# A change to a kernel

A Trainium2 kernel in raw Bass. Each change is traced through the code before it is run; then its result is given, and at the end why.

## The inputs

From the reference program:

~~~python
D_MODEL = 1024
BATCH = 1
SEQ = 512
DEPTH = 1
MIX_WIDTH = D_MODEL
CONV_WIDTH = MIX_WIDTH // 2
CONV_GROUPS = 8
CONV_K = 3
RET_WIDTH = MIX_WIDTH - CONV_WIDTH
RET_HEADS = 4
RET_HEAD_DIM = RET_WIDTH // RET_HEADS
RET_CHUNK = 128
ROPE_BASE = 10000.0
D_FF = 4 * D_MODEL
NORM_EPS = 1e-6
IN_COLS = 3 * CONV_WIDTH + 4 * RET_WIDTH
HEAD_DIM = 64
N_FOX_HEADS = 8
N_DSA_HEADS = 8
N_IDX_HEADS = 4
IDX_DIM = 64
TOPK_MAX = 256
Q_BLOCK = 128
N_BUCKETS = 32
MAX_DISTANCE = 128
D_FF_2 = 4 * D_MODEL
EPS = 1e-6
FOX_W = N_FOX_HEADS * HEAD_DIM
DSA_W = N_DSA_HEADS * HEAD_DIM
SPLIT_SIZES = [
    FOX_W, FOX_W, FOX_W,
    N_FOX_HEADS,
    DSA_W, DSA_W, DSA_W,
    N_IDX_HEADS * IDX_DIM,
    IDX_DIM,
    N_IDX_HEADS,
    D_MODEL, D_MODEL,
]
D_IN = int(sum(SPLIT_SIZES))
SPLIT_POINTS = [int(v) for v in np.cumsum(SPLIT_SIZES)[:-1]]
_drawn_inputs = setup_inputs
def setup_inputs(seed=0):
    out = dict(first_inputs(seed))
    for name, value in second_inputs(seed + 1).items():
        if name != "x":
            out[name + "_2"] = value
    return out
def setup_inputs(seed=0):
    import zlib
    import numpy as np
    out = dict(_drawn_inputs(seed))
    spreads = {}
    factors = {'ret_norm_g': 2.887,
     'g_norm1_2': 5.156,
     'b_forget_2': 7.234,
     'g_norm2_2': 3.928,
     'g_final_2': 2.906}
    for name, (base, spread) in spreads.items():
        noise = np.random.default_rng([zlib.crc32(name.encode()), seed]).standard_normal(out[name].shape)
        drawn = base * np.exp(spread * noise) if base else spread * noise
        out[name] = __import__('jax').numpy.asarray(drawn.astype(out[name].dtype))
    for name, factor in factors.items():
        out[name] = (out[name] * factor).astype(out[name].dtype)
    return out
~~~

## The kernel

This version passes the check below. Parts that the changes do not touch are left out, as marked.

~~~python
from contextlib import ExitStack
import concourse.bass as bass
import numpy as np
from concourse import mybir
F32 = mybir.dt.float32
F32R = mybir.dt.float32r
BF16 = mybir.dt.bfloat16
ALU = mybir.AluOpType
ACT = mybir.ActivationFunctionType
P = 128
T = 512
NT = T // P
D = 1024
KC = D // P
QW = D // 2
NQ = QW // P
DFF = 4 * D
NF = DFF // D
HEADS = 8
HD = 64
# ... lines 21 to 25 left out
BUCKETS = 32
NREL = T + P
MASKED = -3.0e38
TAKEN = -3.4e38
SA, SB, TR, OU = 4, 5, 6, 7
# ... lines 31 to 41 left out
VAT = {}
# ... lines 43 to 46 left out
NVEC = _n
# ... lines 48 to 56 left out
TAT = {}
_n = 0
for _name, _cols in TABS:
    TAT[_name] = _n
    _n += _cols
NTAB = _n
SMALL = TAT["onehot"]
# ... lines 64 to 98 left out
    def __init__(self, before, n, k, dmas=()):
# ... lines 100 to 105 left out
    def turn(self, s, i):
        return self.base[s] + i
    def landed(self, s, i):
        return self.raws[s] + 16 * self.dmas[s] * (i + 1)
def build(nc, tab, x, norm1_g, w_in, conv_w, conv_norm_g, ret_norm_g, w_out, norm2_g, w_up, w_down,
# ... lines 111 to 121 left out
    st_idx = Stage(st_mlp, 1, 3, [1, 1, 3])
# ... lines 123 to 131 left out
    bias_rows = nc.dram_tensor("bias_rows", [HEADS, P, NREL], F32).ap()
# ... lines 133 to 135 left out
    with ctx:
        def sb(name, shape, dt=F32, where=ctx):
            return where.enter_context(nc.sbuf_tensor(name, shape, dt))
        sems = {}
        def sem(name):
            if name not in sems:
                sems[name] = ctx.enter_context(nc.semaphore(name))
            return sems[name]
# ... lines 144 to 150 left out
        scores.close()
# ... lines 152 to 154 left out
        small = sb("small", [P, SMALL])
        ident = small[:, TAT["ident"]:TAT["ident"] + P]
        group64 = small[:, TAT["group64"]:TAT["group64"] + P]
        identb, causalb = sb("identb", [P, P], BF16), sb("causalb", [P, P], BF16)
        ones = sb("ones", [P, P])
        ones_r, group_r = sb("ones_r", [P, P], F32R), sb("group_r", [P, P], F32R)
        epsc, spare = sb("epsc", [P, 1]), sb("spare", [P, 1])
        vec = sb("vec", [P, NVEC])
# ... lines 163 to 166 left out
        bfor = sb("bfor", [HEADS, 1])
# ... lines 168 to 170 left out
        odd = ExitStack()
        probt_odd = sb("probt_odd", [P, TURNED], where=odd)
        prob_evens = sb("prob_evens", [P, 2, KEYROW], where=odd)
        odd.close()
        nt = sb("nt", [P, 3, T])
        nsq = sb("nsq", [P, 2, T])
        nrs = sb("nrs", [P, T])
# ... lines 178 to 186 stand in the diff
        start.close()
        acc = sb("acc", [P, 6 * D], where=one)
        mix = ExitStack()
        rope = sb("rope", [P, 2, T], where=mix)
        cosr, sinr = rope[:, 0, :], rope[:, 1, :]
        ccs = sb("ccs", [P, T], where=mix)
# ... lines 193 to 200 stand in the diff
        turned_done = ExitStack()
        sq_hi = sb("sq_hi", [P, T], F32R, where=turned_done)
        sb("sg_kept", [P, T], where=turned_done)
        sq_lo = sb("sq_lo", [P, T], F32R, where=turned_done)
        turned_done.close()
        osb, sg, silu = sb("osb", [P, T], where=mix), sb("sg", [P, T], where=mix), sb("silu", [P, T], where=mix)
        prod, ycv = sb("prod", [P, T + 2], where=mix), sb("ycv", [P, T], where=mix)
        r1 = sb("r1", [P, T], where=mix)
        r1sq = qf
# ... lines 210 to 215 stand in the diff
        vtoks = sb("vtoks", [P, 2, NT, QW], where=merge)
        q_up, q_dn = sb("q_up", [P, 4, T], F32R, where=merge), sb("q_dn", [P, 4, T], F32R, where=merge)
        merge.close()
        m_hi, m_lo = sb("m_hi", [P, KC, T], F32R, where=two), sb("m_lo", [P, KC, T], F32R, where=two)
        keys_done = ExitStack()
        gates = sb("gates", [P, 4, T], where=keys_done)
        keys_done.close()
        merged = ExitStack()
# ... lines 224 to 226 left out
        merged.close()
# ... lines 228 to 230 left out
        index = ExitStack()
        qi, ki = sb("qi", [P, 2, T], where=index), sb("ki", [P, T], where=index)
        fw = sb("fw", [P, T], where=index)
        index.close()
# ... lines 235 to 237 left out
        two.close()
        last = ExitStack()
        xrow = sb("xrow", [P, NT, D], where=last)
        otok = sb("otok", [P, NT, D], where=last)
        last.close()
        ps = ctx.enter_context(nc.psum_tensor("ps", [P, 8, T], F32))
# ... lines 244 to 247 left out
        bank_free = [sem(f"bank_free{s}") for s in range(SLOTS)]
        def turned(dst, i):
            return bass.AP(dst[:].tensor, dst[:].offset + i * P, [dst[:].ap[0], [KEYROW, i + 1], [1, P]])
# ... lines 251 to 254 left out
        def _(sp):
# ... lines 256 to 267 left out
                             x[0].rearrange("(i p) c -> p i c", p=P)[:, :, c * D // NT:(c + 1) * D // NT]
                             ).then_inc(sem(f"x_in{c}"), 16)
# ... lines 270 to 287 stand in the diff
                             ).then_inc(done, 16)
            x_load(0)
# ... lines 290 to 294 left out
            for name, n in VECS[1:]:
# ... lines 296 to 299 left out
                    src = src.rearrange("a (j p) -> (a j) p", p=P)
                else:
# ... lines 302 to 319 stand in the diff
            def ada_load(q, d, i, b):
                sp.wait_ge(sem(f"ada_used{b}"), q * 4 + 2 * d + i + 1)
# ... lines 322 to 335 stand in the diff
                        load(st_mlp, s, q * 4 + i, (whole, cols(w_up, q * D + i * 4 * P + s * P)))
                        if s == 0:
                            ada_load(q, 0, i, 1)
                        if s == 2:
                            ada_load(q, i, 1 - i, 0)
                for i in range(2):
                    for s in range(4):
                        src = w_down.rearrange("(q k p) n -> q p k n", q=NF, p=P)[
                            ds(q, 1), :, :, ds(i * 4 * P + s * P, P)].rearrange("q p k n -> p (q k) n")
                        load(st_mlp, s, q * 4 + 2 + i, (whole, src))
                        if s == 0:
# ... lines 347 to 355 stand in the diff
            load(st_idx, 1, 0, (whole, cols(w_in_2, W2_QI + P)))
            load(st_idx, 2, 0, (lambda d: d[:, :, 0:HD], cols(w_in_2, W2_KI, HD)),
                 (lambda d: d[:, :, HD:HD + HEADS], cols(w_in_2, W2_F, HEADS)),
                 (lambda d: d[:, :, HD + 32:HD + 32 + IDX_HEADS], cols(w_in_2, W2_WI, IDX_HEADS)))
# ... lines 360 to 365 left out
                load(st_att, 0, g, (whole, cols(w_in_2, at_q + g % NQ * P)))
                load(st_att, 1, g, (whole, cols(w_in_2, at_k + g % NQ * P)))
# ... lines 368 to 373 stand in the diff
                else:
                    src = bass.AP(bias_rows.tensor, P - 1 + 2 * (p - NQ) * P * NREL,
                                  [[NREL - 1, P], [P * NREL, 2], [1, T]])
                sp.dma_start(dst, src).then_inc(sem("tab_in"), 16)
            value_loads(0, W2_FV)
# ... lines 379 to 385 stand in the diff
            sp.wait_ge(sem("ada_ready"), 3)
            sp.dma_start(gate_vec.rearrange("(m p) -> p m", p=P), ada[:, 5 * KC:6 * KC], allow_slow_non_contiguous=True
# ... lines 388 to 398 left out
            with sp.Fori(0, KC // 4) as i:
# ... lines 400 to 403 left out
            for dst, src in ((gate_row, gate_vec), (gfin_row, g_final_2)):
                sp.dma_start(dst[:], bass.AP(src.tensor, src.offset, [[0, P], [1, D]])).then_inc(sem("rows_in"), 16)
            with sp.Fori(0, NF) as q:
                with sp.Fori(0, 2) as i:
                    for s in range(4):
                        load(st_mlp2, s, q * 4 + i, (whole, cols(w_mlp1_2, q * D + i * 4 * P + s * P)))
                with sp.Fori(0, 2) as r:
                    for s in range(4):
                        src = w_mlp2_2.rearrange("(q k p) n -> q p k n", q=NF, p=P)[
# ... lines 413 to 423 left out
        def _(pool):
            for s in range(1, SLOTS):
                pool.sem_inc(lo_ready[s], 1)
            pool.memset(ones[:], 1.0).then_inc(sem("const"), 1)
# ... lines 428 to 452 left out
        def _(pe):
            def unit(st, s, i, r_hi, r_lo, chunk_ready=None, part=(0, KC), cols=P, ks=range(KC), bank=None,
                     opens=True, closes=True):
# ... lines 456 to 468 left out
                if closes:
                    last.then_inc(used[s], 1)
            def square_sum(name, between=None):
                pe.wait_ge(sem("total"), sums_before(name) + KC)
                pe.matmul(ps[:, SA, :], ones[:], nt[:, 2, :], start=True, stop=False)
                if between:
                    between()
# ... lines 476 to 490 stand in the diff
                    last = pe.matmul(ps[:, TR, 2 * i:2 * i + 2], nsq[:, (KC - 1) % 2, i * P:(i + 1) * P], gones[:],
                                     start=False, stop=(i == NT - 1))
                last.then_inc(sem("norm_sum"), 1)
            def roots_turned(half):
                bank, src, done = ((SA, nrs, "norm_rinv"), (3, nsq[:, 0, :], "rinv_f"))[half]
                for i in range(NT):
                    t = slice(i * P, (i + 1) * P)
                    pe.wait_ge(sem("roots_spread"), NT * (1 + half) + i + 1)
                    last = pe.transpose(ps[:, bank, t], src[:, t], ident)
                last.then_inc(sem(done), 1)
            def two_units(st, i, r_hi, r_lo, chunk_ready, ks=range(KC), part=(0, KC), lag=0):
                for step in range(part[0], part[1] + lag):
                    for s in range(2):
                        n = step - lag * s
                        if part[0] <= n < part[1]:
                            unit(st, s, i, r_hi, r_lo, chunk_ready if s == 0 else None, part=(n, n + 1), ks=ks,
                                 opens=(n == 0), closes=(n == KC - 1))
            for s in range(SLOTS):
                pe.sem_inc(used[s], 1)
            def turn_in(i, m):
                return pe.transpose(ps[:, SA + m % 4, i * P:(i + 1) * P], xtok[:, i, m * P:(m + 1) * P], ident)
            pe.wait_ge(sem("const"), 1)
            for _ in range(9):
                pe.matmul(ps[:, NT - 1, 0:P], ones[:], ones[:], start=True, stop=True)
            pe.wait_ge(sem("gain_in"), 32)
            pe.transpose(ps[:, KC - 1, 0:KC], vrow[0:KC, :], ident[0:KC, 0:KC]).then_inc(sem("gain_turned"), 1)
            def turn_chunks(c):
                pe.wait_ge(sem(f"x_in{c}"), 16)
                for m in (2 * c, 2 * c + 1):
# ... lines 520 to 523 left out
                    for i in range(NT):
                        last = turn_in(i, m)
# ... lines 526 to 536 stand in the diff
                    t = slice(b * P, (b + 1) * P)
                    last = pe.matmul(ps[:, SA, t], kf[:, t], qf[:, t], start=True, stop=True)
                last.then_inc(sem("ret_s"), 1)
                for b in range(NT - 1):
                    last = pe.transpose(ps[:, SB, b * P:(b + 1) * P], kf[:, b * P:(b + 1) * P], ident)
                last.then_inc(sem("ret_s"), 1)
            def ret_states(p):
# ... lines 544 to 546 left out
                for b in range(NT - 1):
                    last = pe.matmul(ps[:, TR, b * P:(b + 1) * P], ktok[:, b * P:(b + 1) * P], vtok[:, b, ds(p * P, P)],
                                     start=True, stop=True)
                last.then_inc(sem("ret_o"), 1)
            def ret_out(p):
                pe.wait_ge(sem("sdec_ready"), NT * p + NT)
                for i in range(NT):
                    t = slice(i * P, (i + 1) * P)
                    last = pe.matmul(ps[:, OU, t], sdec[:, t], vtok[:, i, ds(p * P, P)], start=True, stop=(i == 0))
                    if i > 0:
                        last = pe.matmul(ps[:, OU, t], qf[:, t], state[:, i - 1, :], start=False, stop=True)
                last.then_inc(sem("ret_o"), 1)
            def unit_and_out(st, j, p):
                unit(st, 0, j, u_hi, u_lo, part=(0, 3), closes=False)
                ret_states(p)
                unit(st, 0, j, u_hi, u_lo, part=(3, KC - 1), opens=False, closes=False)
# ... lines 563 to 614 left out
            unit(st_ret, 0, 0, u_hi, u_lo, part=(0, 2), closes=False)
            pe.wait_ge(sem("x_ready"), KC)
            pe.wait_ge(sem("roots_spread"), NT)
            for i in range(NT):
# ... lines 619 to 628 stand in the diff
                ret(j, j - 1)
            def conv_sum(p):
                pe.wait_ge(sem("csq_ready"), p + 1)
                if p == NQ - 1:
                    pe.matmul(ps[:, SB, :], group64, nsq[:, 1, :], start=True, stop=True
# ... lines 634 to 636 left out
                pe.matmul(ps[:, SB, :], group_r[:], sq_hi[:], start=True, stop=False)
                pe.matmul(ps[:, SB, :], group_r[:], sq_lo[:], start=False, stop=True).then_inc(sem("conv_sum"), 1)
# ... lines 639 to 641 left out
            for j, cut in ((1, 5), (2, 3), (3, 0)):
                unit(st_conv, 0, j, u_hi, u_lo)
                unit(st_conv, 1, j, u_hi, u_lo)
                if cut:
                    unit(st_conv, 2, j, u_hi, u_lo, part=(0, cut), closes=False)
# ... lines 647 to 687 left out
            with pe.Fori(0, 2) as i:
                mlp_down(st_mlp, "mlp", 0, i)
            mlp_parts(st_mlp, "mlp", "n2", 1, NF - 1)
            with pe.Fori(0, 2) as i:
                mlp_up(st_mlp, "n2", NF - 1, i)
            mlp_down(st_mlp, "mlp", NF - 1, 0)
            def ada_rows(n, at, opens=True, closes=True):
                for g in range(4):
                    j = 4 * n + g
                    last = pe.matmul(ps[32 * g:32 * g + 32, SB, :], pick[:, 32 - at:64 - at], acc[:, j * QW:(j + 1) * QW],
                                     start=opens, stop=closes)
                if closes:
                    last.then_inc(sem("ada_sum"), 1)
            def ada_turned(half):
                pe.wait_ge(sem("arow_ready"), half + 1)
                for b in range(4):
                    last = pe.transpose(ps[:, (OU, SB)[half], b * P:(b + 1) * P], adaw[:, half, b * P:(b + 1) * P], ident)
# ... lines 705 to 707 left out
            ada_rows(0, 0)
            for s in range(4):
                unit(st_mlp, s, NF * 4 - 1, y_hi, y_lo)
# ... lines 711 to 720 stand in the diff
                for k in range(KC):
                    c = slice(k * P, (k + 1) * P)
# ... lines 723 to 733 left out
                    pe.matmul(ps[:, OU, :], w_hi[:, 2, c], u_hi[:, k, :], start=(k == 0), stop=False)
# ... lines 735 to 740 left out
                for k in range(KC):
                    pe.matmul(ps[:, OU, :], w_hi[:, 2, k * P:(k + 1) * P], u_lo[:, k, :], start=False, stop=False)
                pe.wait_ge(lo_ready[2], st.turn(2, 0) + 1)
                for k in range(KC):
                    last = pe.matmul(ps[:, OU, :], w_lo[:, 2, k * P:(k + 1) * P], u_hi[:, k, :], start=False, stop=(k == KC - 1))
# ... lines 746 to 770 left out
            def idx_scores(n):
# ... lines 772 to 777 left out
                pe.matmul(ps[:, SA + n % 2, 0:(i + 1) * P], qi[b:b + HD, h // 2, i * P:(i + 1) * P],
                          ki[b:b + HD, 0:(i + 1) * P], start=True, stop=True).then_inc(sem("idx_s"), 1)
# ... lines 780 to 803 left out
            def pv(p, i):
# ... lines 805 to 808 left out
                for j in range(i + 1):
                    for hh in range(2):
                        b = HD * hh
                        at = j * KEYROW + i * P
                        last = pe.matmul(ps[b:b + HD, OU, i * P:(i + 1) * P],
                                         vtoks[:, p // NQ, j, p % NQ * P + b:p % NQ * P + b + HD],
                                         probts[hh][:, at:at + P], start=(j == 0), stop=(j == i))
                last.then_inc(sem("att_o"), 1)
            def pairs(st, s, i):
                def one(k0):
                    return lambda: unit(st, s, i, u_hi, u_lo, part=(k0, k0 + 2), opens=(k0 == 0), closes=(k0 + 2 == KC))
                return [one(k0) for k0 in range(0, KC, 2)]
            def value_slot(r, s, between=None):
# ... lines 822 to 832 left out
                if s < SLOTS - 1:
                    for kk in range(2):
# ... lines 835 to 840 stand in the diff
                        if between:
                            between()
                else:
                    for i in range(NT):
                        block(0, i)
                        block(1, i).then_inc((sem("values"), used[s])[i == NT - 1], 1)
                        if between and i == 1:
                            between()
            n = 0
            def two_scores():
                nonlocal n
                for _ in range(2):
# ... lines 853 to 862 left out
            for _ in range(KC + LOOK - 2):
# ... lines 864 to 1001 left out
        def _(act):
            def cast(st, s, i):
# ... lines 1004 to 1008 left out
                act.activation(w_hi[:, s, :], raw[:, s, :], ACT.Copy).then_inc(hi_ready[s], 1)
# ... lines 1010 to 1022 left out
            def row_copy(n, bank, i, c):
                act.wait_ge(sem("x_turned"), KC + n + 1)
                act.activation(xrow[:, i, c * QW:(c + 1) * QW], ps[:, bank, :], ACT.Copy).then_inc(sem("xrow_ready"), 1)
            def ada_row_copy(half):
                act.wait_ge(sem("ada_sum"), 2 * half + 1)
                act.activation(adaw[:, half, 0:QW], ps[:, SB, :], ACT.Copy).then_inc(sem("arow_ready"), 1)
            def norm(name, shift):
                if name == "n3":
                    act.wait_ge(sem("both_sums"), 2)
                    act.activation(rinv[:, 0:NT], mneg[:, 0:NT], ACT.Sqrt).then_inc(sem("norm_root"), 1)
                    act.wait_ge(sem("both_sums"), 3)
                    act.activation(rinv[:, NT:2 * NT], mneg[:, NT:2 * NT], ACT.Sqrt).then_inc(sem("norm_root"), 1)
                    act.wait_ge(sem("both_sums"), 5)
                    act.wait_ge(sem("const"), 2)
                    for i in range(NT):
                        act.activation(nsq[:, 0, i * P:(i + 1) * P], ones[:], ACT.Copy, scale=rinv[:, NT + i:NT + i + 1]
                                       ).then_inc(sem("roots_spread"), 1)
                else:
                    row_copy(0, SB, 0, 0)
                    act.wait_ge(sem("norm_sum"), NORMS.index(name))
                    act.activation(nrs[:], ps[:, SA, :], ACT.Sqrt, bias=epsc[:, 0:1], scale=1.0 / D
                                   ).then_inc(sem("norm_root"), 1)
                    for m in range(KC):
                        if m == 0:
                            row_copy(1, TR, 1, 0)
                        act.wait_ge(sem("norm_t"), KC * SHIFTED.index(name) + m + 1)
                        act.activation(u_hi[:, m, :], xg[:, m, :], ACT.Copy).then_inc(sem("norm_hi"), 1)
                        if 2 <= m <= 4:
                            row_copy(m, (OU, 2, 3)[m - 2], (2, 0, 1)[m - 2], (0, 1, 1)[m - 2])
                    return
                for m in range(KC):
                    act.wait_ge(sem("norm_t"), KC * SHIFTED.index(name) + m + 1)
                    act.activation(u_hi[:, m, :], nt[:, m % 3, :], ACT.Identity,
# ... lines 1056 to 1061 stand in the diff
            act.dma_start(vrow[0:KC, :], norm1_g.rearrange("(j p) -> j p", p=P)).then_inc(sem("gain_in"), 16)
            act.dma_start(small[:, P:SMALL], tab[:, P:SMALL]).then_inc(sem("small_in"), 16)
            act.wait_ge(sem("const"), 2)
            fetch_sqrt()
            def first_half(half):
                c = slice(half * QW, (half + 1) * QW)
                act.wait_ge(*((sem("w_first"), 16) if half == 0 else (raw_ready[0], 16)))
                act.activation(w_hi[:, 0, c], raw[:, 0, c], ACT.Copy).then_inc(hi_ready[0], 1)
            def value_evac(st, r, i0=0, i1=NT):
                for i in range(i0, i1):
# ... lines 1072 to 1075 left out
                    if st is st_rv:
                        act.activation(vtok[:, i, :], ps[:, i, :], ACT.Copy, scale=rootc[:, i:i + 1]).then_inc(bank_free[i], 1)
                    else:
                        act.activation(vtoks[:, r - 1, i, :], ps[:, i, :], ACT.Copy).then_inc(bank_free[i], 1)
            first_half(0)
            act.wait_ge(sem("gain_ready"), 1)
            for m in range(KC):
                act.wait_ge(sem("x_turned"), m + 1)
                act.activation(u_hi[:, m, :], ps[:, SA + m % 4, :], ACT.Copy,
                               scale=vec[:, VAT["norm1_g"] + m:VAT["norm1_g"] + m + 1]).then_inc(sem("norm_hi"), 1)
# ... lines 1086 to 1097 left out
            act.activation(rootc[:], rootc[:], ACT.Sqrt, bias=epsc[:, 0:1], scale=1.0 / D
# ... lines 1099 to 1101 left out
            value_evac(st_rv, 0, 0, 2)
            cast(st_ret, 2, 0)
# ... lines 1104 to 1114 stand in the diff
                act.activation(ktok[:], ps[:, SB, 0:KEYROW], ACT.Copy, scale=onward[:, ds(p, 1)]
                               ).then_inc(sem("ktok_ready"), 1)
            def osq(p):
                act.wait_ge(sem("ret_o"), 2 * p + 2)
                for i in range(NT):
                    t = slice(i * P, (i + 1) * P)
                    act.activation(nsq[:, 0, t], ps[:, OU, t], ACT.Square, scale=outward[:, ds(p, 1)], accum_out=rowsum[:, i:i + 1]
                                   ).then_inc(sem("ret_sq"), 1)
            def ret_root(p):
                act.wait_ge(sem("ret_sq"), NT * p + NT)
                act.activation(rinv[:, 0:NT], rowsum[:, 0:NT], ACT.Sqrt, bias=epsc[:, 0:1], scale=1.0 / P
                               ).then_inc(sem("ret_root"), 1)
            def ret_hi(p):
                act.wait_ge(sem("ret_y"), p + 1)
                act.activation(y_hi[:, ds(NQ + p, 1), :], nt[:, 1:2, :], ACT.Copy).then_inc(sem("ret_hi"), 1)
# ... lines 1130 to 1157 left out
            def conv_hi(p):
                act.wait_ge(sem("conv_t"), p + 1)
                act.activation(y_hi[:, ds(p, 1), :], nt[:, 0:1, :], ACT.Copy).then_inc(sem("conv_hi"), 1)
# ... lines 1161 to 1178 left out
            for i in range(KC // 4):
                for s in range(4):
# ... lines 1181 to 1184 left out
                    act.wait_ge(sem("vec_ready"), 1)
                    act.activation(u_hi[:, ds(i * 4 + s, 1), :], xres[:, ds(i * 4 + s, 1), :], ACT.Copy,
                                   scale=vec[:, ds(VAT["norm2_g"] + i * 4 + s, 1)]).then_inc(sem("norm_hi"), 1)
                    square("n2", i * 4 + s, "x_mixed", 0, s)
            def mlp(st, name, next_norm):
# ... lines 1190 to 1234 left out
                def sum_rounded(s):
                    if s == 1:
                        act.activation(sq_hi[:], nt[:, 2, :], ACT.Copy).then_inc(sem("sum_hi"), 1)
# ... lines 1238 to 1268 left out
            act.activation(rfin[:], ps[:, 3, :], ACT.Copy).then_inc(sem("root_f"), 1)
            for s in range(2):
                ahead(st_idx, s + 1, 0)
            for s in range(2):
                act.wait_ge(used[s], st_idx.turn(s, 0) + 1)
                act.activation(qi[:, s, P:T], ps[:, s, P:T], ACT.Copy).then_inc(bank_free[s], 1)
            act.wait_ge(used[2], st_idx.turn(2, 0) + 1)
            act.activation(fw[0:HD, :], ps[HD:P, OU, :], ACT.Copy).then_inc(sem("fw_ready"), 1)
            act.activation(ki[0:HD, :], ps[0:HD, OU, :], ACT.Copy).then_inc(sem("ki_ready"), 1)
            act.activation(ki[HD:P, :], ps[0:HD, OU, :], ACT.Copy).then_inc(sem("ki_ready"), 1)
# ... lines 1279 to 1281 left out
            for s in range(3):
                act.wait_ge(bank_free[s], st_idx.turn(s, 0) + 1)
                act.sem_inc(sem("qi_ready"), 1)
            act.wait_ge(sem("fgate_abs"), 1)
            act.activation(nt[0:HEADS, 1, :], nt[0:HEADS, 1, :], ACT.Exp, scale=-1.0).then_inc(sem("fgate_act"), 1)
# ... lines 1287 to 1289 left out
            def relu(n):
                i = n // IDX_HEADS + 1
                act.wait_ge(sem("idx_s"), n + 1)
                act.activation(ps[:, SA + n % 2, 0:(i + 1) * P], ps[:, SA + n % 2, 0:(i + 1) * P], ACT.Relu,
                               scale=HD ** -0.5).then_inc(sem("relu_ready"), 1)
            def q_hi(g, dup):
                at = 2 * (g % 2)
                if not dup:
                    act.wait_ge(used[0], st_att.turn(0, g) + 1)
                    act.activation(q_up[0:HD, at, :], ps[0:HD, 0, :], ACT.Copy).then_inc(sem("q_hi"), 1)
                    act.activation(q_up[HD:P, at + 1, :], ps[HD:P, 0, :], ACT.Copy).then_inc(sem("q_hi"), 1)
                else:
                    act.activation(q_up[HD:P, at, :], ps[0:HD, 0, :], ACT.Copy).then_inc(sem("q_hi"), 1)
                    act.activation(q_up[0:HD, at + 1, :], ps[HD:P, 0, :], ACT.Copy).then_inc(sem("q_hi"), 1)
            def k_hi(g):
                at = 2 * (g % 2)
                act.wait_ge(used[1], st_att.turn(1, g) + 1)
                act.activation(k_both[0:HD, at, :], ps[0:HD, 1, :], ACT.Copy).then_inc(sem("k_hi"), 1)
                act.activation(k_both[HD:P, at + 1, :], ps[HD:P, 1, :], ACT.Copy).then_inc(sem("k_hi"), 1)
            def exps(p, n):
                act.wait_ge(sem("att_logit"), 8 * p + n + 1)
                act.activation(prob(n), prob(n), ACT.Exp, bias=mneg[:, n:n + 1], scale=-1.0,
                               accum_out=rowsum[:, n:n + 1]).then_inc(sem("att_exp"), 1)
            def turned_last(p):
                act.wait_ge(sem("att_t"), 8 * p + 7)
                wait(act, sem("att_o"), NT * p)
                act.activation(turned(probt_even, NT - 1), ps[:, TURNS[0], :].rearrange("p (j t) -> p j t", t=P), ACT.Copy
                               ).then_inc(sem("probt_ready0"), 1)
            def turned_odd(p, i):
# ... lines 1319 to 1321 left out
                act.activation(turned(probt_odd, i), ps[:, TURNS[1], 0:keys].rearrange("p (j t) -> p j t", t=P), ACT.Copy
                               ).then_inc(sem("probt_ready1"), 1)
# ... lines 1324 to 1339 stand in the diff
            value_evac(st_val, 1, 2, NT)
            ahead(st_val, 0, 1)
            ahead(st_val, 1, 1)
            act.wait_ge(sem("forget_ready"), 1)
# ... lines 1344 to 1350 stand in the diff
            k_hi(0)
            ahead(st_att, 1, 0)
# ... lines 1353 to 1359 left out
            def gate_copy(s):
                act.wait_ge(used[s], st_bra.turn(s, 0) + 1)
                act.activation(gates[:, s, :], ps[:, s, :], ACT.Copy).then_inc(bank_free[s], 1)
# ... lines 1363 to 1371 left out
            def m_round(m):
                act.wait_ge(sem("merged"), m + 1)
                act.activation(m_hi[:, m, :], nt[:, 2, :], ACT.Copy).then_inc(sem("m_hi"), 1)
# ... lines 1375 to 1479 left out
        def _(dve):
# ... lines 1481 to 1496 left out
            def norm(name, gain, shift):
                if name == "n3":
                    dve.wait_ge(sem("norm_sum"), NORMS.index(name))
                    f, g = ps[:, TR, 0:2 * NT:2], ps[:, TR, 1:2 * NT:2]
                    dve.tensor_scalar(mneg[:, 0:NT], f, EPS / D, EPS * EPS, ALU.mult, ALU.add
                                      ).then_inc(sem("both_sums"), 1)
                    dve.wait_ge(sem("both_sums"), 1)
                    dve.scalar_tensor_tensor(mneg[:, 0:NT], g, 1.0 / D, mneg[:, 0:NT], ALU.mult, ALU.add
                                             ).then_inc(sem("both_sums"), 1)
                    dve.tensor_scalar(mneg[:, NT:2 * NT], f, 1.0 / D, EPS, ALU.mult, ALU.add
                                      ).then_inc(sem("both_sums"), 1)
                    for half in range(2):
                        c = slice(half * NT, (half + 1) * NT)
                        dve.wait_ge(sem("norm_root"), ROOTED.index(name) + 1 + half)
                        dve.reciprocal(rinv[:, c], rinv[:, c]).then_inc(sem("both_sums"), 1)
                        if half:
                            break
                        dve.wait_ge(sem("both_sums"), 4)
# ... lines 1515 to 1549 left out
            dve.tensor_copy(identb[:], ident).then_inc(sem("masks"), 1)
            dve.memset(prod[:, 0:2], 0.0).then_inc(sem("masks"), 1)
            dve.wait_ge(sem("gain_turned"), 1)
            dve.tensor_copy(vec[:, 0:KC], ps[:, KC - 1, 0:KC]).then_inc(sem("gain_ready"), 1)
# ... lines 1554 to 1562 left out
            dve.tensor_copy(causalb[:], small[:, TAT["causal"]:TAT["causal"] + P]).then_inc(sem("masks"), 1)
            dve.wait_ge(sem("const"), 1)
            dve.tensor_copy(ones_r[:], ones[:]).then_inc(sem("masks"), 1)
# ... lines 1566 to 1578 left out
            dve.wait_ge(sem("vec_ready"), 1)
# ... lines 1580 to 1597 left out
            def ret_states(p):
                dve.wait_ge(sem("ret_o"), 2 * p + 1)
                dve.tensor_copy(state[:, 0, :], ps[:, TR, 0:P]).then_inc(sem("sdec_ready"), 1)
                for b in range(1, NT - 1):
                    dve.wait_ge(sem("sdec_ready"), NT * p + b + 1)
                    dve.scalar_tensor_tensor(state[:, b, :], state[:, b - 1, :], apart[:, ds(p, 1)],
                                             ps[:, TR, b * P:(b + 1) * P], ALU.mult, ALU.add).then_inc(sem("sdec_ready"), 1)
# ... lines 1605 to 1713 left out
            def ada_piece(q, d, i, b):
# ... lines 1715 to 1718 left out
                c = vec[:, ds(VAT["c_2"] + 2 * q + d, 1)]
# ... lines 1720 to 1725 left out
            def wout(st, scale, done, next_norm, gained=False):
                clear_total(next_norm)
                for i in range(KC // 4):
                    for s in range(4):
                        m = i * 4 + s
                        add(st, i, s, m, m, scale(m), done)
# ... lines 1732 to 1735 left out
                                              ).then_inc(sem("gained"), 1)
                        if i * 4 + s < KC - 1:
# ... lines 1738 to 1744 stand in the diff
            dve.tensor_tensor(nt[:, 2, :], nt[:, 2, :], nsq[:, (KC - 1) % 2, :], ALU.add).then_inc(sem("sum_full"), 1)
            def modulation(half):
# ... lines 1747 to 1749 left out
                turned_ada = ps[:, (OU, SB)[half], :].rearrange("p (b g r) -> p g b r", b=4, g=4)
                for n in range(1 + half):
                    c = slice(a + 16 * n, a + 16 * (n + 1))
                    dve.tensor_tensor(ada[:, c].rearrange("p (g b) -> p g b", g=4), turned_ada[:, :, :, n],
                                      vec[:, VAT["b_ada_2"]:VAT["b_ada_2"] + 6 * KC][:, c].rearrange("p (g b) -> p g b", g=4),
# ... lines 1755 to 1757 left out
                dve.scalar_tensor_tensor(gain[:], ada[:, at:at + KC], 1.0, vec[:, g_at:g_at + KC],
                                         ALU.add, ALU.mult).then_inc(sem("gains"), 1)
                if half == 0:
                    dve.wait_ge(sem("gains"), 1)
                    dve.tensor_tensor(gain1[:], gain1[:], vec[:, VAT["final_norm_g"]:VAT["final_norm_g"] + KC],
# ... lines 1763 to 1819 left out
            def mlp_rows():
# ... lines 1821 to 1869 left out
                for s in range(SLOTS):
                    dve.wait_ge(raw_ready[s], st.landed(s, NF * 4 - 1))
# ... lines 1872 to 1893 left out
                def last_front():
                    dve.wait_ge(used[1], st.turn(1, NF * 4 - 1) + 1)
# ... lines 1896 to 1898 left out
                def last_quarter(h):
                    if h == 0:
                        dve.wait_ge(sem("values"), q * 2 * (NT - 1) + (VALUES + NT - 1 + NT))
                    else:
                        dve.wait_ge(used[SLOTS - 1], st.turn(SLOTS - 1, NF * 4 - 1) + 1)
# ... lines 1904 to 1925 left out
            dve.tensor_tensor(gsq[:], vec[:, VAT["final_norm_g"]:VAT["final_norm_g"] + KC],
                              vec[:, VAT["final_norm_g"]:VAT["final_norm_g"] + KC], ALU.mult).then_inc(sem("squares"), 1)
            dve.wait_ge(sem("squares"), 2)
            dve.tensor_copy(gones[:, 0:1], ones[:, 0:1]).then_inc(sem("squares"), 1)
# ... lines 1930 to 1945 left out
            dve.memset(q_dn[0:HD, 1:4:2, :].bitcast(F32), 0.0).then_inc(sem("q_ready"), 1)
# ... lines 1947 to 1949 left out
            dve.tensor_scalar(nt[0:HEADS, 1, :], f, bfor[:, 0:1], None, ALU.add).then_inc(sem("fgate_log"), 1)
            dve.tensor_scalar(nt[0:HEADS, 2, :], f, bfor[:, 0:1], 0.0, ALU.add, ALU.min).then_inc(sem("fgate_log"), 1)
# ... lines 1952 to 1954 left out
            dve.memset(nrs[0:HEADS, :], 1.0).then_inc(sem("fgate_abs"), 1)
# ... lines 1956 to 2006 left out
            def logits(p, n):
# ... lines 2008 to 2012 left out
                if p < NQ:
                    tab = tab2[:, 2 * (p % 2) + n % 2, 0:keys]
                else:
                    tab = tab2[:, 2 * (p % 2) + n % 2, T - keys:T]
# ... lines 2017 to 2135 left out
~~~

## The check

Each version is built for the chip and then run in the instruction-level simulator with its race detector on. The run must end, and the outputs must be finite and agree with the reference within bounds. A version can fail by a data race, a semaphore race, a deadlock, NaN or inf, wrong values, a read of memory that it has not written, or a refusal by the build. The simulator fills memory that was never written with NaN and refuses most reads of bytes that still belong to an earlier tile.

## Change 1, to the kernel above

~~~diff
--- before.py
+++ after.py
@@ -178,9 +178,6 @@
         one = ExitStack()
         fades = sb("fades", [P, P + 4 * NQ], where=one)
         keep, within, onward, apart, outward = [fades[:, 0:P]] + [fades[:, P + n * NQ:P + (n + 1) * NQ] for n in range(4)]
-        rows_made = ExitStack()
-        fbrow = sb("fbrow", [HEADS, NREL], where=rows_made)
-        rows_made.close()
         start = ExitStack()
         xtok = sb("xtok", [P, NT, D], where=start)
         vtok = sb("vtok", [P, NT, QW], where=start)
@@ -193,8 +190,6 @@
         qf, kf = sb("qf", [P, T], where=mix), sb("kf", [P, T], where=mix)
         pre = ExitStack()
         vrow = sb("vrow", [NVEC, P], where=pre)
-        oneh = sb("oneh", [BUCKETS, NREL], where=pre)
-        rbias = sb("rbias", [BUCKETS, HEADS], where=pre)
         pre.close()
         sdec = sb("sdec", [P, T], where=mix)
         ktok, state = sb("ktok", [P, KEYROW], where=mix), sb("state", [P, NT - 1, P], where=mix)
@@ -210,6 +205,9 @@
         mix.close()
         adaw = sb("adaw", [P, 2, 6 * D // 4], where=one)
         gones, pick = sb("gones", [P, 2], where=one), sb("pick", [P, 64], where=one)
+        fbrow = sb("fbrow", [HEADS, NREL], where=one)
+        oneh = sb("oneh", [BUCKETS, NREL], where=one)
+        rbias = sb("rbias", [BUCKETS, HEADS], where=one)
         one.close()
         two = ExitStack()
         merge = ExitStack()
@@ -270,18 +268,6 @@
             def ret_loads(j):
                 for s, at in enumerate([W1_RQ, W1_RK, W1_RG]):
                     load(st_ret, s, j, (whole, cols(w_in, at + j * P)))
-            def brow_copy():
-                sp.wait_ge(sem("brow_read"), 2)
-                sp.dma_start(bias_rows[:, 0:1, :],
-                             bass.AP(fbrow[:].tensor, fbrow[:].offset, [fbrow[:].ap[0], [0, 1], [1, NREL]])
-                             ).then_inc(sem("brow_out"), 16)
-            def brow_spread(j):
-                if j == 0:
-                    sp.wait_ge(sem("brow_out"), 16)
-                h = 2 * j * P * NREL
-                sp.dma_start(bass.AP(bias_rows.tensor, h + NREL, [[P * NREL, 2], [NREL, P - 1], [1, NREL]]),
-                             bass.AP(bias_rows.tensor, h, [[P * NREL, 2], [0, P - 1], [1, NREL]])
-                             ).then_inc(sem("brow_out"), 16)
             def value_rows(s, k0, k1, done):
                 sp.dma_start(raw[:, s, k0 * QW:k1 * QW].rearrange("p (k m) -> p k m", m=QW),
                              w_in.rearrange("(k p) n -> p k n", p=P)[:, 2 * s + k0:2 * s + k1, W1_RV:W1_RV + QW]
@@ -302,18 +288,14 @@
                     src = src.rearrange("(j p) -> j p", p=P)
                 sp.dma_start(vrow[VAT[name]:VAT[name] + n, :], src
                               ).then_inc(sem("vrow_in"), 16)
-            sp.dma_start(oneh[:], tab[0:BUCKETS, TAT["onehot"]:TAT["onehot"] + NREL]).then_inc(sem("bias_in"), 16)
-            sp.dma_start(rbias[:], rel_bias_2).then_inc(sem("bias_in"), 16)
             sp.dma_start(bfor[:], b_forget_2.rearrange("(h a) -> h a", a=1)).then_inc(sem("rope_in"), 16)
             sp.dma_start(rope[:], tab[:, TAT["cos"]:TAT["cos"] + 2 * T].rearrange("p (a t) -> p a t", a=2)
                           ).then_inc(sem("rope_in"), 16)
             ret_loads(0)
             sp.dma_start(fades[:], tab[:, TAT["keep"]:TAT["keep"] + P + 4 * NQ]).then_inc(sem("decay_in"), 16)
             ret_loads(1)
-            brow_copy()
             with sp.Fori(2, NQ) as j:
                 ret_loads(j)
-            brow_spread(0)
             with sp.Fori(0, NQ) as j:
                 for s, at in enumerate([W1_CC, W1_CH, W1_CB]):
                     load(st_conv, s, j, (whole, cols(w_in, at + j * P)))
@@ -322,14 +304,15 @@
                 src = w_ada_2.rearrange("(q k p) n -> q k p n", q=NF, p=P)[
                     ds(q, 1), d, :, ds(i * 3 * D + b * 3 * D // 2, 3 * D // 2)]
                 sp.dma_start(adaw[:, b, :], src.rearrange("q p n -> p (q n)")).then_inc(sem(f"ada_in{b}"), 16)
-            brow_spread(1)
             for i in range(KC // 4):
                 for s in range(4):
                     load(st_out, s, i, (whole, cols(w_out, i * 4 * P + s * P)))
                     if i == 1 and s == 2:
                         sp.wait_ge(sem("mix_done"), 1)
                         ada_load(0, 0, 0, 0)
-            brow_spread(2)
+                        sp.dma_start(oneh[:], tab[0:BUCKETS, TAT["onehot"]:TAT["onehot"] + NREL]
+                                     ).then_inc(sem("bias_in"), 16)
+                        sp.dma_start(rbias[:], rel_bias_2).then_inc(sem("bias_in"), 16)
             def quarter(q, last=False):
                 for i in range(2):
                     for s in range(4):
@@ -347,9 +330,7 @@
                             ada_load(q, 1, i, 1)
                         if s == 2 and not (last and i == 1):
                             ada_load(q + i, 1 - i, 1 - i, 0)
-            quarter(0)
-            brow_spread(3)
-            with sp.Fori(1, NF - 1) as q:
+            with sp.Fori(0, NF - 1) as q:
                 quarter(q)
             quarter(NF - 1, True)
             load(st_idx, 0, 0, (whole, cols(w_in_2, W2_QI)))
@@ -368,6 +349,8 @@
             def tab_load(p):
                 if p >= 2:
                     sp.wait_ge(sem("att_logit"), 8 * (p - 1))
+                if p == NQ:
+                    sp.wait_ge(sem("brow_out"), 16 * (NQ + 1))
                 dst = tab2[:, 2 * (p % 2):2 * (p % 2) + 2, :]
                 if p < NQ:
                     src = bass.AP(forget_rows.tensor, 2 * p * T, [[0, P], [T, 2], [1, T]])
@@ -379,7 +362,6 @@
             value_loads(1, W2_DV)
             att_loads(0)
             sp.wait_ge(sem("ada_sum"), 4)
-            sp.wait_ge(sem("brow_out"), 16 * (NQ + 1))
             sp.wait_ge(sem("forget_out"), 16)
             tab_load(0)
             tab_load(1)
@@ -476,15 +458,14 @@
                 pe.wait_ge(sem("norm_sq"), sums_before(name) + KC)
                 pe.matmul(ps[:, SA, :], ones[:], nsq[:, (KC - 1) % 2, :], start=False, stop=True
                           ).then_inc(sem("norm_sum"), 1)
-            def both_sums():
+            def both_sums(between):
                 pe.wait_ge(sem("total_f"), KC)
                 pe.wait_ge(sem("total"), sums_before("n3") + KC)
                 for i in range(NT):
                     t = slice(i * P, (i + 1) * P)
                     pe.matmul(ps[:, TR, 2 * i:2 * i + 1], nt[:, 1, t], ones[:, 0:1], start=(i == 0), stop=False)
                     pe.matmul(ps[:, TR, 2 * i + 1:2 * i + 2], nt[:, 2, t], ones[:, 0:1], start=False, stop=False)
-                for _ in range(2):
-                    pe.matmul(ps[:, SB, 0:2 * P], ones[:], small[:, 0:2 * P], start=True, stop=True)
+                between()
                 pe.wait_ge(sem("norm_sq"), sums_before("n3") + KC)
                 pe.wait_ge(sem("squares"), 4)
                 for i in range(NT):
@@ -526,11 +507,13 @@
                     last.then_inc(sem("x_turned"), 1)
             def bias_rows_made():
                 pe.wait_ge(sem("bias_in"), 32)
-                pe.matmul(ps[0:HEADS, SB, :], rbias[:], oneh[:, 0:T], start=True, stop=True)
-                pe.matmul(ps[0:HEADS, OU, 0:P], rbias[:], oneh[:, T:NREL], start=True, stop=True
+                pe.wait_ge(bank_free[2], st_idx.turn(2, 0))
+                pe.matmul(ps[0:HEADS, 2, :], rbias[:], oneh[:, 0:T], start=True, stop=True)
+                pe.matmul(ps[0:HEADS, TR, 2 * P:3 * P], rbias[:], oneh[:, T:NREL], start=True, stop=True
                           ).then_inc(sem("brow_done"), 1)
+            def vectors_turned():
                 pe.wait_ge(sem("vrow_in"), 16 * (len(VECS) - 1))
-                pe.transpose(ps[:, OU, P:P + NVEC], vrow[:], ident[0:NVEC, 0:NVEC]).then_inc(sem("brow_done"), 1)
+                pe.transpose(ps[:, OU, 0:NVEC], vrow[:], ident[0:NVEC, 0:NVEC]).then_inc(sem("vec_turned"), 1)
             def ret_scores(p):
                 pe.wait_ge(sem("qk_ready"), 2 * p + 2)
                 for b in range(NT):
@@ -619,10 +602,9 @@
                 last = pe.transpose(ps[:, SA, i * P:(i + 1) * P], osb[:, i * P:(i + 1) * P], ident)
             last.then_inc(sem("gain_turned"), 1)
             unit(st_ret, 0, 0, u_hi, u_lo, part=(2, KC), opens=False)
-            bias_rows_made()
+            vectors_turned()
             unit(st_ret, 1, 0, u_hi, u_lo)
             unit(st_ret, 2, 0, u_hi, u_lo)
-            pe.wait_ge(sem("brow_read"), 2)
             pe.wait_ge(sem("vec_ready"), 1)
             ret_scores(0)
             with pe.Fori(1, NQ) as j:
@@ -711,10 +693,10 @@
                 if s == 1:
                     ada_turned(0)
             pe.wait_ge(sem("acc_done"), PIECES + 1)
-            both_sums()
-            ada_rows(1, 0, closes=False)
+            both_sums(lambda: ada_rows(1, 0, closes=False))
             ada_rows(2, 1, opens=False)
             roots_turned(0)
+            bias_rows_made()
             roots_turned(1)
             def idx_units():
                 st, q = st_idx, slice(P, T)
@@ -835,6 +817,8 @@
                         for i in range(NT):
                             if s == 0 and kk == 0:
                                 pe.wait_ge(bank_free[i], st_idx.turn(2, 0) if r == 0 and i == 2 else st_val.turn(i, r))
+                                if r == 0 and i == 2:
+                                    pe.wait_ge(sem("brow_read"), 1)
                             last = block(kk, i)
                         if kk == 1:
                             last.then_inc(used[s], 1)
@@ -1056,6 +1040,13 @@
                                    bias=ada[:, shift + m:shift + m + 1]).then_inc(sem("norm_hi"), 1)
                     if m == 2:
                         ada_row_copy(1)
+                    if m == 4:
+                        act.wait_ge(sem("brow_done"), 1)
+                        act.activation(fbrow[:, 0:T], ps[0:HEADS, 2, :], ACT.Copy, scale=HD ** 0.5
+                                       ).then_inc(sem("brow_read"), 1)
+                    if m == 6:
+                        act.activation(fbrow[:, T:NREL], ps[0:HEADS, TR, 2 * P:3 * P], ACT.Copy, scale=HD ** 0.5
+                                       ).then_inc(sem("brow_read"), 1)
             for s in range(1, SLOTS):
                 act.sem_inc(hi_ready[s], 1)
             act.dma_start(small[:, 0:P], tab[:, 0:P]).then_inc(sem("gain_in"), 16)
@@ -1104,11 +1095,8 @@
             value_evac(st_rv, 0, 2, NT)
             act.wait_ge(sem("gain_turned"), 2)
             act.activation(r1[:], ps[:, SA, :], ACT.Copy).then_inc(sem("r1_ready"), 1)
-            act.wait_ge(sem("brow_done"), 1)
-            act.activation(fbrow[:, 0:T], ps[0:HEADS, SB, :], ACT.Copy, scale=HD ** 0.5).then_inc(sem("brow_read"), 1)
-            act.wait_ge(sem("brow_done"), 2)
-            act.activation(fbrow[:, T:NREL], ps[0:HEADS, OU, 0:P], ACT.Copy, scale=HD ** 0.5).then_inc(sem("brow_read"), 1)
-            act.activation(vec[:, KC:NVEC], ps[:, OU, P + KC:P + NVEC], ACT.Copy).then_inc(sem("vec_ready"), 1)
+            act.wait_ge(sem("vec_turned"), 1)
+            act.activation(vec[:, KC:NVEC], ps[:, OU, KC:NVEC], ACT.Copy).then_inc(sem("vec_ready"), 1)
             def keys_turned(p):
                 act.wait_ge(sem("decay_in"), 16)
                 act.wait_ge(sem("ret_s"), 2 * p + 2)
@@ -1324,16 +1312,31 @@
             def y_evac(p):
                 act.wait_ge(sem("att_o"), NT * (p + 1))
                 act.activation(y_hi[:, ds(p, 1), :], ps[:, OU:OU + 1, :], ACT.Copy).then_inc(sem("att_hi"), 1)
+            def brow_copy():
+                act.wait_ge(sem("brow_read"), 2)
+                act.dma_start(bias_rows[:, 0:1, :],
+                              bass.AP(fbrow[:].tensor, fbrow[:].offset, [fbrow[:].ap[0], [0, 1], [1, NREL]])
+                              ).then_inc(sem("brow_out"), 16)
+            def brow_spread(j):
+                if j == 0:
+                    act.wait_ge(sem("brow_out"), 16)
+                h = 2 * j * P * NREL
+                act.dma_start(bass.AP(bias_rows.tensor, h + NREL, [[P * NREL, 2], [NREL, P - 1], [1, NREL]]),
+                              bass.AP(bias_rows.tensor, h, [[P * NREL, 2], [0, P - 1], [1, NREL]])
+                              ).then_inc(sem("brow_out"), 16)
             ahead(st_val, 0, 0)
+            brow_copy()
             relu(0)
             relu(1)
             ahead(st_val, 1, 0)
             for n in range(2, 6):
                 relu(n)
             ahead(st_val, 2, 0)
+            brow_spread(0)
             for n in range(6, 10):
                 relu(n)
             ahead(st_val, 3, 0)
+            brow_spread(1)
             relu(10)
             value_evac(st_val, 1, 0, 2)
             relu(11)
@@ -1344,7 +1347,9 @@
             act.dma_start(forget_rows, nt[0:HEADS, 1, :]).then_inc(sem("forget_out"), 16)
             ahead(st_val, 2, 1)
             ahead(st_val, 3, 1)
+            brow_spread(2)
             value_evac(st_val, 2)
+            brow_spread(3)
             q_hi(0, False)
             q_hi(0, True)
             ahead(st_att, 0, 0)
@@ -1738,7 +1743,6 @@
                             add_square(next_norm, i * 4 + s)
                         if gained and i == 1 and s % 2:
                             ada_piece(0, 0, 0, s // 2)
-            dve.wait_ge(sem("brow_out"), 16)
             wout(st_out, lambda m: 1.0, "x_mixed", "n2", gained=True)
             dve.wait_ge(sem("norm_sq"), sums_before("n2") + KC)
             dve.wait_ge(sem("total"), sums_before("n2") + KC)
~~~

### Trace

1. The hunks, in order.
- Allocation: `fbrow` leaves `rows_made`, `oneh` and `rbias` leave `pre`. All three go to `one`, after `gones, pick`.
- SP: the `oneh`/`rbias` loads move to `st_out` i=1, s=2, after `mix_done`. `brow_copy`, `brow_spread` and their waits leave SP. `quarter` runs from 0 in one Fori. The wait for `brow_out` 80 moves into `tab_load(NQ)`.
- PE: `both_sums` takes `ada_rows(1, 0)` in place of two dummy matmuls. `bias_rows_made` moves between `roots_turned(0)` and `(1)`, writing bank 2 and TR columns 256 to 383. `vectors_turned` is new, on OU. `value_slot` gains a wait for `brow_read` 1.
- ACT: the `fbrow` copies move into `norm("n3")` at m=4 and m=6. The vector copy waits `vec_turned`. The bias DMAs are now issued by ACT, during and after the index scores.
- DVE: `wait_ge(sem("brow_out"), 16)` before `wout` is removed.

2. Offsets of the new tiles, in bytes per partition from the base of `one`. `fades` is 144 floats: 0 to 576. `start` closes before `acc`, so `acc` takes 576 to 25152 (6*1024*4). `mix` closes before `adaw`, so `adaw` starts again at 25152 and takes 12288, to 37440. `gones` (8) and `pick` (256) end near 37704. Then `fbrow` is 37704 to 40264, `oneh` 40264 to 42824, `rbias` to 42856. Padding of small tiles moves these by tens of bytes at most.

3. Offsets in `mix`, which shares that range: `rope` 25152 to 29248, `ccs` to 31296, `qf, kf` to 35392, `vrow` overlaid from there, `sdec` 35392 to 37440. `ktok` is `KEYROW` floats; three turned blocks fill it, so 384 floats gives 38976. `state` (3*128 floats) ends at 40512. Then `turned_done`: `sq_hi` 40512 to 42560, `sg_kept` to 44608, `sq_lo` to 46656. The overlays `osb`, `sg`, `silu` take the same three places. `r1` ends at about 52808, so the 42856 of `one`'s tail adds no peak and space is not at issue.

4. Removing `oneh` and `rbias` from `pre` does not move `sdec`, because `pre` closes before it.

5. Is `oneh` alone in 40264 to 42824 from its load to its read? The load is issued after `sp.wait_ge(sem("mix_done"), 1)`, which is meant to end the use of `mix`. Its read is `rbias[:], oneh[:, 0:T]` in `bias_rows_made`, after the whole first MLP. Between them ACT's `mlp` holds `def sum_rounded(s)` with `act.activation(sq_hi[:], nt[:, 2, :], ACT.Copy).then_inc(sem("sum_hi"), 1)`.

6. Which MLP is that? Its input is `nt[:, 2, :]`, and DVE completes that total right after `wout(st_out, ..., "n2", gained=True)`, with `.then_inc(sem("sum_full"), 1)`. So the rounded sum is that of norm n2, whose consumer is the first MLP. The call itself is left out, but `sum_full` in the printed lines belongs to n2. Thus `sq_hi` lives on after `mix_done`. In the old layout the tail of `one` ended at 37704, below 40512, so nothing met it.

7. The overlap is 40512 to 42560 on partitions 0 to 31, the larger part of `oneh`: from about column 62 through about column 573. If `KEYROW` were 512, `sq_hi` would be 41024 to 43072 and would still cover most of `oneh` and `rbias` too.

8. Is the `oneh` DMA ordered with the `sq_hi` write? Its only increment is `bias_in`, and the only printed wait on it is PE's `pe.wait_ge(sem("bias_in"), 32)`, much later. ACT waits on weight loads issued after it, but the Trainium skill's DMA page says completion is not FIFO per issuing engine, and that the ordering is the DMA's own completion semaphore. The two writes are likely unordered, and if the DMA lands first, `sq_hi` replaces the one-hot rows before the matmul reads them.

9. Does the Fori over `quarter(0)` matter? It calls the same body at q=0; the removed piece was only `brow_spread(3)`. No harm.

10. `ada_rows` between the halves of `both_sums`: it writes SB with start, the second half accumulates in TR. These are different banks, so `first_mm` cannot clear the TR sums. `acc_done` is waited for beforehand.

11. Can `bias_rows_made` meet DVE's reads of TR? `roots_turned(0)` waits `roots_spread` up to 2*NT. Half 0's spread follows `both_sums` 4, past the three instructions that read `f` and `g`. Bank 2 is guarded by `bank_free[2]` at `st_idx.turn(2, 0)`, the value that `value_slot` also uses. That closes it on the printed lines; the half-0 spread itself is left out.

12. Does ACT's wait for `brow_done` at m=4 deadlock? PE needs `bias_in`, bank 2 and `roots_turned(0)`, none of which needs norm chunk 4. `roots_turned(1)` needs the ACT spreads, issued before the m loop. No cycle appears.

13. The SP wait for 80 in `tab_load(4)`: one `brow_copy` plus four spreads give 5*16 = 80, all issued by ACT without needing the table of p=4. `brow_spread(0)` waits for 16 before reading row 0. Sound.

14. The removed DVE wait protected the old `fbrow`, which lay under `acc`. The new `fbrow` lies past `acc`, so that wait has no remaining purpose. Overlays of `fbrow` by `two` depend partly on omitted lines.

15. Weighing: the firm finding is `oneh` against `sq_hi`: a DMA write and an ACT write to the same SBUF bytes with no wait for `bias_in` between them, met at the start of the first MLP. Wrong bias values would be the later consequence. The race detector is expected to report the unordered writes first. The remaining doubt is the omitted call of `sum_rounded`. The forecast is a data race.

Verdict before the run: it fails with a data race (chance of passing: 6 in 100).

### Result

The version read memory that it had not written, or went out of bounds.

~~~text
RuntimeError: Attempt to read data for sbuf tensor oneh (id: 67) accessed memory that's potentially conflicting with
  - sq_hi (line 138, 
~~~

## Trying a fix

Steps 5 to 8 found this fault. The cut message names `oneh` (id: 67) as the tile read and `sq_hi` (line 138) as the conflicting owner, matching step 7's overlap. The repair can issue the load after the n2 rounded sum; moving it before `quarter(NF - 1, True)` keeps the tiles in place.

~~~diff
--- before.py
+++ after.py
@@ -311,7 +311,4 @@
                         sp.wait_ge(sem("mix_done"), 1)
                         ada_load(0, 0, 0, 0)
-                        sp.dma_start(oneh[:], tab[0:BUCKETS, TAT["onehot"]:TAT["onehot"] + NREL]
-                                     ).then_inc(sem("bias_in"), 16)
-                        sp.dma_start(rbias[:], rel_bias_2).then_inc(sem("bias_in"), 16)
             def quarter(q, last=False):
                 for i in range(2):
@@ -333,4 +330,7 @@
             with sp.Fori(0, NF - 1) as q:
                 quarter(q)
+            sp.dma_start(oneh[:], tab[0:BUCKETS, TAT["onehot"]:TAT["onehot"] + NREL]
+                         ).then_inc(sem("bias_in"), 16)
+            sp.dma_start(rbias[:], rel_bias_2).then_inc(sem("bias_in"), 16)
             quarter(NF - 1, True)
             load(st_idx, 0, 0, (whole, cols(w_in_2, W2_QI)))
~~~

By the last quarter, SP has waited for slots whose casts likely follow PE units issued after the n2 sum, so the last write and read of `sq_hi` precede the load. PE still waits for `bias_in` 32, and no tile moves. Left-out lines carry the risk: another user of those bytes during the MLP, a slot wait that reaches back too little, or a hidden conflict of `fbrow` or `oneh` with tiles of `two`. A pass is more likely than not. Chance of passing: 68 in 100.

The patched version passed the check.

The run confirms that moving the load after the Fori over the earlier quarters is enough; the patched version was not run on a chip. The order of `sq_hi`'s last use before the load was inferred partly from left-out lines, as the forecast's "likely" says. The patch cures the fault. It gives up the early load and its overlap with most of the first MLP. Allocating `oneh` past `sq_lo` is another possible place.

## Why change 1 failed

The deciding rule is the check's: most reads of bytes that another tile has since taken are refused. Before the change `oneh` lay in `pre` and was read before the first retention scores, ahead of the first MLP's write of `sq_hi`.

A chip would be harmed (not run): with the load landed first, the matmul would take rounded sums for one-hot rows and give wrong biases.

The trace in hindsight. Steps 2 to 8 reached the right pair, bytes and writer. Step 15 went wrong: "The race detector is expected to report the unordered writes first." It assumed that without a wait on the load's own semaphore the load and the `sq_hi` write are unordered.

The check states that the simulator "refuses most reads of bytes that still belong to an earlier tile". The run was refused at the read, and no race between the two writes was reported before it. Step 15 put "Wrong bias values" after the race and never weighed the refused read, although step 8 had the decisive clause: "`sq_hi` replaces the one-hot rows before the matmul reads them".

The figures recount correctly up to padding: 40512 − 40264 is 248 bytes, about column 62, and the overlap ends near column 573. The patched version passed with the tiles where they were, so no second fault was hidden that the check reports.

To carry over. When a tile moves to another stack of allocations, add up its new bytes and list every tile over them that is written between its load and its read. If one is, expect the refused read of another tile's bytes, or the race if nothing orders the two writes.
